# A change to a kernel

A Trainium2 kernel in raw Bass for eight cores. Each change is traced through the code before it is run; then its result is given, and at the end why.

## The inputs

From the reference program:

~~~python
D_MODEL = 1024
BATCH = 1
SEQ = 512
DEPTH = 1
N_META = 16
MLA_HEADS = 8
QK_NOPE_DIM = 128
QK_ROPE_DIM = 64
V_HEAD_DIM = 128
Q_LORA_RANK = 384
KV_LORA_RANK = 256
ROPE_THETA = 10000.0
Q_BLOCK = 128
SOFTMAX_SCALE = (QK_NOPE_DIM + QK_ROPE_DIM) ** -0.5
D_ATTN = MLA_HEADS * V_HEAD_DIM
SSM_HEADS = 16
SSM_HEAD_DIM = 64
SSM_GROUPS = 2
HEADS_PER_GROUP = SSM_HEADS // SSM_GROUPS
SSM_STATE = 128
SSM_CONV = 4
CHUNK = 128
D_SSM = SSM_HEADS * SSM_HEAD_DIM
D_XBC = D_SSM + 2 * SSM_GROUPS * SSM_STATE
D_MIX = D_ATTN + D_SSM
D_FF = 2816
FFN_CONV = 3
EPS = 1e-6
IN_SPLITS = (Q_LORA_RANK, KV_LORA_RANK, QK_ROPE_DIM, D_SSM, D_XBC, SSM_HEADS)
D_IN = sum(IN_SPLITS)
kernel_name = 'hymba_mla_ssd_convffn_layer'
_drawn_inputs = setup_inputs
def setup_inputs(seed: int = 0) -> dict:
    key = jax.random.key(seed)
    ks = jax.random.split(key, 26)
    f32 = jnp.float32
    def nrm(k, shape, scale):
        return scale * jax.random.normal(k, shape, f32)
    def gain(k, n):
        return 1.0 + 0.05 * jax.random.normal(k, (DEPTH, n), f32)
    dt0 = jnp.exp(jax.random.uniform(ks[17], (DEPTH, SSM_HEADS), f32, math.log(1e-3), math.log(1e-1)))
    return {
        'x': nrm(ks[0], (BATCH, SEQ, D_MODEL), 1.0),
        'meta_tokens': nrm(ks[1], (N_META, D_MODEL), 1.0),
        'norm_mix_pre': gain(ks[2], D_MODEL),
        'norm_mix_post': gain(ks[3], D_MODEL),
        'norm_ffn_pre': gain(ks[4], D_MODEL),
        'norm_ffn_post': gain(ks[5], D_MODEL),
        'w_in': nrm(ks[6], (DEPTH, D_MODEL, D_IN), D_MODEL ** -0.5),
        'q_a_norm': gain(ks[7], Q_LORA_RANK),
        'w_uq': nrm(ks[8], (DEPTH, Q_LORA_RANK, MLA_HEADS, QK_NOPE_DIM + QK_ROPE_DIM), Q_LORA_RANK ** -0.5),
        'kv_a_norm': gain(ks[9], KV_LORA_RANK),
        'w_ukv': nrm(ks[10], (DEPTH, KV_LORA_RANK, MLA_HEADS, QK_NOPE_DIM + V_HEAD_DIM), KV_LORA_RANK ** -0.5),
        'attn_out_norm': gain(ks[11], D_ATTN),
        'ssm_conv_w': nrm(ks[12], (DEPTH, SSM_CONV, D_XBC), SSM_CONV ** -0.5),
        'ssm_conv_b': nrm(ks[13], (DEPTH, D_XBC), 0.02),
        'ssm_dt_bias': dt0 + jnp.log(-jnp.expm1(-dt0)),
        'ssm_A_log': jnp.log(jax.random.uniform(ks[14], (DEPTH, SSM_HEADS), f32, 1.0, 16.0)),
        'ssm_D': 1.0 + 0.1 * jax.random.normal(ks[15], (DEPTH, SSM_HEADS), f32),
        'ssm_norm': gain(ks[16], D_SSM),
        'w_out': nrm(ks[18], (DEPTH, D_MIX, D_MODEL), D_MIX ** -0.5),
        'w_up': nrm(ks[19], (DEPTH, D_MODEL, 2 * D_FF), D_MODEL ** -0.5),
        'ffn_conv_w': nrm(ks[20], (DEPTH, FFN_CONV, 2 * D_FF), FFN_CONV ** -0.5),
        'ffn_conv_b': nrm(ks[21], (DEPTH, 2 * D_FF), 0.02),
        'w_down': nrm(ks[22], (DEPTH, D_FF, D_MODEL), D_FF ** -0.5),
    }
def setup_inputs(seed=0):
    import zlib
    import numpy as np
    out = dict(_drawn_inputs(seed))
    spreads = {}
    factors = {'ssm_conv_b': 3.247, 'ffn_conv_b': 3.312}
    for name, (base, spread) in spreads.items():
        noise = np.random.default_rng([zlib.crc32(name.encode()), seed]).standard_normal(out[name].shape)
        drawn = base * np.exp(spread * noise) if base else spread * noise
        out[name] = __import__('jax').numpy.asarray(drawn.astype(out[name].dtype))
    for name, factor in factors.items():
        out[name] = (out[name] * factor).astype(out[name].dtype)
    return out
~~~

## The kernel

This version passes the check below. Parts that the changes do not touch are left out, as marked.

~~~python
from contextlib import ExitStack
import concourse.bass as bass
import numpy as np
from concourse import mybir
F32 = mybir.dt.float32
F32R = mybir.dt.float32r
BF16 = mybir.dt.bfloat16
ALU = mybir.AluOpType
ACT = mybir.ActivationFunctionType
AX = mybir.AxisListType
P = 128
BANK = 512
CORES = 8
D, SEQ, META = 1024, 512, 16
TOK = META + SEQ
OWN = SEQ // CORES
HALO = 2
WIN = OWN + HALO
W0 = TOK - WIN
HALF = TOK // 2
KD = D // P
HEADS, NOPE, ROPE, DV = 8, 128, 64, 128
R_Q, R_KV = 384, 256
KQ, KKV = R_Q // P, R_KV // P
SCALE = float(NOPE + ROPE) ** -0.5
SH, SP, GROUPS, STATE, TAPS = 16, 64, 2, 128, 4
D_SSM = SH * SP
XT = D_SSM // P
# ... lines 29 to 31 left out
PAST = 4
KEYT = PAST + 1
D_FF, FTAPS = 2816, 3
KF = D_FF // P
CF = 2 * KF
UPC = KF // 2
ROWS = HEADS * WIN
RT = 5
RW = 106
CWIN = 70
# ... lines 42 to 51 left out
V_FW = V_CB + CT
V_FB = V_FW + FTAPS * CF
# ... lines 54 to 57 left out
STREAM = (
    [("kd", KD * 80, True), ("kv0", D, True), ("kv1", D, True)]
    + [(f"q{i}", 2 * R_Q, False) for i in range(4)]
# ... lines 61 to 68 stand in the diff
    + [block for c in range(UPC + 1) for block in
       [(f"up{4 * c + i}", D, False) for i in range(4) if c < UPC] + [(f"dn{2 * c - 2 + j}", D, False) for j in range(2) if c]]
)
AT = {name: i for i, (name, _, _) in enumerate(STREAM)}
SPLITS = [name for name, _, split in STREAM if split]
SPLIT_AT = {name: j for j, name in enumerate(SPLITS)}
SLOTS = 10
PARTS = 5
EXTRA = 14
FFN = AT["up0"]
X_PARTS = ((0, 1), (1, 2), (2, 4), (4, 6), (6, 8))
X_PART = [k0 for k0, k1 in X_PARTS for _ in range(k0, k1)]
def slot_at(i):
# ... lines 82 to 85 left out
    turn = (i - FFN - EXTRA) % (SLOTS + EXTRA)
# ... lines 87 to 91 left out
def layer(nc, x_t, x_win, weights, vectors, skip, gains, cos, sin, rope_win, score_mask, y_t):
    with ExitStack() as ctx:
        def sem(name):
            return ctx.enter_context(nc.semaphore(name))
        top = [(nc.sbuf_base + 63) // 64 * 64]
# ... lines 97 to 111 left out
        ones = fixed("ones", [P, P])
        after = fixed("after", [P, P])
        upto = fixed("upto", [WIN, WIN])
# ... lines 115 to 123 left out
        dtm = fixed("dt_past", [P, 2, PAST, SH])
        w_st = fixed("state_weights", [P, PAST, SH])
        acs = fixed("acs", [WIN, 2, SH])
        exp_a = fixed("exp_a", [SH, 1])
        rstd_kv = fixed("rstd_kv", [P, TOK])
        o_x = top[0]
        xhi = fixed("x_hi", [P, KD, TOK], F32R)
        xlo = fixed("x_lo", [P, KD, TOK], F32R)
        o_x_end = top[0]
        whi = [fixed(f"weights_hi_{i}", [P, D], F32R) for i in range(PARTS)]
        b_t = fixed("b_t", [P, GROUPS, TOK])
        c_t = fixed("c_t", [P, GROUPS, WIN])
        o_b_tok = top[0]
        b_tok = fixed("b_tok", [P, PAST, GROUPS * STATE])
        zs = fixed("z_silu", [P, XT, WIN])
        xpad = [fixed(f"xpad_{i}", [P, TAPS - 1 + TOK + 1]) for i in range(2)]
        conv = [fixed(f"conv_{i}", [P, TOK]) for i in range(2)]
        tanh_c = fixed("tanh_conv", [P, TOK])
        o_late = top[0]
# ... lines 143 to 145 left out
        o_ctw = top[0]
        ctw = fixed("c_decayed", [P, SH, WIN])
        gpost_rows = fixed("gain_post_rows", [KD, P])
        gpost = fixed("gain_post", [P, KD])
        sums = fixed("square_sums", [P, WIN])
        rstd_w = fixed("rstd_window", [P, 2, WIN])
        rstd_q = fixed("rstd_q", [P, WIN])
        rope_w = fixed("rope_window", [P, WIN])
        ones_r = fixed("ones_rounded", [WIN, P], F32R)
        da_hi = fixed("dt_a_hi", [WIN, SH], F32R)
        da_lo = fixed("dt_a_lo", [WIN, SH], F32R)
        acs_hi = nc.alloc_sbuf_tensor_at("acs_moving_hi", [WIN, SH, WIN], F32R, offset=o_ctw)
        acs_lo = nc.alloc_sbuf_tensor_at("acs_moving_lo", [WIN, SH, WIN], F32R, offset=o_b_tok)
        pool0 = top[0]
        POOL = 28
        def at(name, shape, off, dt=F32):
            assert off * TB + size(shape, dt) <= POOL * TB, name
            return nc.alloc_sbuf_tensor_at(name, shape, dt, offset=pool0 + int(off * TB))
        top[0] += POOL * TB
# ... lines 165 to 167 left out
        kvr = at("kv_raw", [P, KKV, TOK], 0)
        kvsq = at("kv_square", [P, KKV, TOK], 2)
# ... lines 170 to 177 left out
        o_lat = at("o_lat", [P, KKV, ROWS], 23)
# ... lines 179 to 184 left out
        kv_t = at("kv_t", [P, KKV, TOK], 12)
        kv_tok = at("kv_tok", [P, KEYT, R_KV], 14)
# ... lines 187 to 194 left out
        yg = at("y_gated", [P, XT, WIN], 2)
        ssm_t = at("ssm_t", [P, XT, WIN], 4)
        mix_n = at("mix_n", [P, KD, WIN], 1)
        x2g = at("x2_by_gain", [P, KD, WIN], 2)
        gain_b = at("gain_last", [P, D], 5)
        dec = at("decay", [WIN, SH, WIN], 26)
        skip_d = at("skip_diagonal", [WIN, SH, WIN], 7)
        xs_tok = at("xs_tok", [WIN, D_SSM], 18)
        state = at("state", [P, D_SSM], 20)
        off = [o_x]
        def late(name, shape, dt=F32):
            t = nc.alloc_sbuf_tensor_at(name, shape, dt, offset=off[0])
            off[0] += (size(shape, dt) + 63) // 64 * 64
# ... lines 208 to 213 left out
        h1_own = late("h1_own", [OWN, D])
# ... lines 215 to 226 left out
        probs_lo_end = nc.alloc_sbuf_tensor_at("probs_lo_end", [TOK - PAST * P, ROWS], F32R,
                                               offset=o_late + 4 * KEYT * R_KV)
        assert 4 * (KEYT * R_KV + ROWS) <= 2 * 4 * D
        wlo = [nc.alloc_sbuf_tensor_at(f"weights_lo_{i}", [P, D], F32R, offset=o) for i, o in enumerate(slots)]
        ps = ctx.enter_context(nc.psum_tensor("ps", [P, 8, BANK], F32))
# ... lines 232 to 244 left out
        s_evac = sem("tile_copied")
        s_dtx, s_dtl, s_dt, s_dtt, s_smt = (
            sem(n) for n in ("dt_biased", "dt_log", "dt_ready", "dt_turned", "dt_cols"))
        s_dtm, s_suf, s_wexp, s_wst = sem("dt_masked"), sem("decay_sums"), sem("decay_exps"), sem("state_weights")
        s_kswap, s_kpe = sem("k_pe_swapped"), sem("k_pe_ready")
        s_decm = sem("decays_times_cb")
        s_kvsq, s_kvss, s_rkv, s_kvt, s_kvturn, s_kvtok = (
            sem(n) for n in ("kv_squared", "kv_sums", "rstd_kv", "kv_t_ready", "kv_turned", "kv_tok_ready"))
        s_kpesw, s_kpe2, s_dahi = sem("k_pe_turned_halves"), sem("k_pe_both"), sem("dt_a_hi")
# ... lines 254 to 257 left out
        s_kvhi, s_kvlo, s_kthi, s_ktlo = sem("kv_hi"), sem("kv_lo"), sem("kv_tok_hi"), sem("kv_tok_lo")
        s_plo = sem("probs_lo")
        s_S, s_max, s_exp, s_P, s_T, s_pt = (
            sem(n) for n in ("scores_ready", "max_ready", "exps_ready", "probs_ready", "probs_turned", "probs_t"))
        s_ztanh, s_zs = sem("z_tanh"), sem("z_silu")
        s_ol, s_olc = sem("o_lat_done"), sem("o_lat_copied")
        s_xg, s_gpost = sem("x_window_normed"), sem("gain_post")
        s_osq, s_ocopy, s_osum, s_oss, s_rat, s_at = (
            sem(n) for n in ("o_squared", "o_copied", "o_squares_added", "o_square_sums", "rstd_attn", "attn_t"))
        s_conv, s_tanh, s_silu = sem("conv_done"), sem("conv_tanh"), sem("silu_ready")
# ... lines 268 to 271 left out
        s_amov, s_acsb, s_ctwe, s_ctw, s_seg, s_dect, s_decx, s_dec2, s_skipd, s_cb, s_M = (
            sem(n) for n in ("acs_moving", "acs_broadcast", "acs_exps", "c_decayed", "segments", "segments_subtracted",
# ... lines 274 to 288 left out
        def used(name):
            return s_used, AT[name] + 1
# ... lines 291 to 294 left out
        def pair(b, r=P, w=HALF):
            return ps[0:r, 2 * b:2 * b + 2, 0:w]
# ... lines 297 to 303 left out
        TILES = [("kd", 80, 0), ("kv0", P, 2), ("kv1", P, 4), ("B0", P, 0), ("B1", P, 6)] + \
                [(f"xs{m}", P, 2 - 2 * (m % 2)) for m in range(XT)]
        TILE = {name: n for n, (name, _, _) in enumerate(TILES)}
        BANK_OF = {name: b for name, _, b in TILES}
        CONVS = ["B0", "B1", "C0", "C1"] + [f"xs{m}" for m in range(XT)]
        CONV_CH = {"B0": XT, "B1": XT + 1, "C0": XT + 2, "C1": XT + 3} | {f"xs{m}": m for m in range(XT)}
        ST_SSQ, ST_RQ, ST_NM, ST_DEN, ST_RDEN, ST_LAST, ST_EPS = 0, 2, 4, 10, 16, 42, 60
        eps = stat[:, ST_EPS:ST_EPS + 1]
# ... lines 312 to 364 left out
            def step(ins):
                ins.then_inc(s_pool, 1)
                n[0] += 1
# ... lines 368 to 398 left out
        def _(act):
            sc = nc.scalar
            n = [0]
            def step(ins):
                ins.then_inc(s_act, 1)
                n[0] += 1
# ... lines 405 to 407 left out
            def upper_upto(last):
                while made[0] <= last:
                    j = made[0]
                    made[0] += 1
                    w = STREAM[AT[SPLITS[j]]][1]
                    act.wait_ge(*landed(SPLITS[j]))
                    if before(part_at, j):
                        act.wait_ge(s_used, AT[SPLITS[before(part_at, j)[-1]]] + 1)
                    sc.activation(whi[part_at(j)][:, 0:w], block_of(SPLITS[j]), ACT.Copy).then_inc(s_hi, 1)
# ... lines 417 to 424 left out
            def rstd_of_parts(dst, last, bias, bias_ready, squared, signal):
# ... lines 426 to 429 left out
                sc.activation(dst, dst, ACT.Exp, scale=-0.5).then_inc(signal, 1)
# ... lines 431 to 447 left out
            sc.activation(ones_r[:, :], ones[0:WIN, :], ACT.Copy).then_inc(s_xw, 1)
            sc.activation(xw[:, :, :], x32[:, :, W0:TOK], ACT.Copy).then_inc(s_xw, 1)
# ... lines 450 to 458 left out
            sc.activation(dt_b[:, :], dt_b[:, :], ACT.Ln, bias=1.0).then_inc(s_dtl, 1)
            for j in range(KKV):
                act.wait_ge(s_evac, TILE[f"kv{j}"] + 1)
# ... lines 462 to 466 left out
            sc.activation(smt[0:WIN, PAST, :], ps[0:WIN, 7, PAST * 48:KEYT * 48], ACT.Copy).then_inc(s_smt, 1)
            sc.activation(gpost[:, :], ps[:, 7, KEYT * 48:KEYT * 48 + KD], ACT.Copy).then_inc(s_gpost, 1)
# ... lines 469 to 471 left out
            sc.activation(two(kpe_t[ROPE:P, :]), ps[ROPE:P, 2:4, 0:HALF], ACT.Copy, scale=-1.0).then_inc(s_kpe2, 1)
# ... lines 473 to 475 left out
            sc.activation(w_st[:, :, :], ps[:, 7, 0:PAST * SH].rearrange("p (t h) -> p t h", h=SH), ACT.Exp)\
                .then_inc(s_wexp, 1)
            step(sc.activation(acs[:, 0, :], ps[0:WIN, 7, PAST * SH:KEYT * SH], ACT.Copy))
            sc.activation(acs[:, 1, :], ps[0:WIN, 7, PAST * SH:KEYT * SH], ACT.Exp).then_inc(s_wexp, 1)
            act.wait_ge(s_kvt, KKV)
            act.wait_ge(s_kpe, 1)
            act.wait_ge(s_ropew, 1)
            sc.activation(kv_hi[:, :, :], kv_t[:, :, :], ACT.Copy).then_inc(s_kvhi, 1)
# ... lines 484 to 490 stand in the diff
            act.wait_ge(*used("uk1"))
            for ct in range(KKV):
                sc.activation(two(qlat_hi[:, ct, :]), pair(2 + ct), ACT.Copy).then_inc(s_qlhi, 1)
            upper_upto(SPLIT_AT["B1"])
            def tanh_of(name, w=TOK):
                i = CONVS.index(name)
                act.wait_ge(s_conv, i + 1)
                if i:
                    act.wait_ge(s_silu, i)
                sc.activation(tanh_c[:, 0:w], conv[i % 2][:, 0:w], ACT.Tanh).then_inc(s_tanh, 1)
            def decays(half):
                act.wait_ge(s_dect, half + 1)
                h = slice(HG * half, HG * (half + 1))
                sc.activation(dec[:, h, :], dec[:, h, :], ACT.Exp).then_inc(s_decx, 1)
                act.wait_ge(s_acsb, half + 1)
                sc.activation(ctw[:, h, :].rearrange("p (b h) l -> p b (h l)", b=2), ps[:, 6:8, 0:4 * WIN], ACT.Exp)\
                    .then_inc(s_ctwe, 1)
            def turned(r):
# ... lines 509 to 512 left out
                sc.activation(probs_t[0:TOK - PAST * P, PAST, RW * r:RW * r + w], ps[0:TOK - PAST * P, 5, 0:w],
                              ACT.Copy).then_inc(s_pt, 1)
            for r in range(RT + 1):
                if r < RT:
# ... lines 517 to 520 left out
                    sc.activation(two(probs[r % 2][0:w, :]), pair((r + 1) % 2, w), ACT.Exp, scale=SCALE,
                                  bias=col(ST_NM + r, w), accum_out=col(ST_DEN + r, w)).then_inc(s_exp, 1)
                if r:
                    turned(r - 1)
                if r == 0:
                    tanh_of("B0")
                if r == 2:
                    tanh_of("B1")
                    act.wait_ge(s_kvtok, 1)
# ... lines 530 to 556 stand in the diff
            def xs_copies(m):
                act.wait_ge(s_xturn, m + 1)
                sc.activation(xs_tok[:, m * P:(m + 1) * P], ps[0:WIN, 5, 0:P], ACT.Copy).then_inc(s_xw_tok, 1)
            def state_copy(d):
                act.wait_ge(s_st, d + 1)
                sc.activation(state[:, 2 * d * P:2 * (d + 1) * P], ps[:, 6, 0:2 * P], ACT.Copy).then_inc(s_stc, 1)
            def square_y(g):
                act.wait_ge(s_yg, g + 1)
                t = slice(4 * g, 4 * g + 4)
                sc.activation(sq[1][:, t, :], yg[:, t, :], ACT.Square).then_inc(s_ysq, 1)
# ... lines 567 to 572 stand in the diff
                    sc.activation(b_tok[:, :, 0:STATE], ps[:, 4, :].rearrange("p (t c) -> p t c", c=P), ACT.Copy)\
                        .then_inc(s_btok, 1)
                    act.wait_ge(s_bturn, 2)
                    sc.activation(b_tok[:, :, STATE:], ps[:, 5, :].rearrange("p (t c) -> p t c", c=P), ACT.Copy)\
                        .then_inc(s_btok, 1)
                if 1 <= m <= XT:
# ... lines 579 to 585 left out
            for g in range(GROUPS):
# ... lines 587 to 589 left out
                sc.activation(rstd_w[:, g, :], rstd_w[:, g, :], ACT.Exp, scale=-0.5).then_inc(s_ry, 1)
            act.wait_ge(*used(f"out{2 * KD - 1}"))
# ... lines 592 to 598 left out
            sc.activation(sums[:, :], sums[:, :], ACT.Exp, scale=-0.5).then_inc(s_rpost, 1)
# ... lines 600 to 606 left out
            sc.activation(rstd_w[:, 0, :], rstd_w[:, 0, :], ACT.Exp, scale=-0.5).then_inc(s_rff, 1)
            sc.preload_act_table(ACT.Tanh)
            def value_tap(b):
                act.wait_ge(*used(f"up{4 * b + 3}"))
                if b >= 2:
                    act.wait_ge(s_actf, b - 1)
                w, bias = V_FW + 2 * CF + KF + 2 * b, V_FB + KF + 2 * b
                sc.activation(cv[b % 2][:, 2, :], ps[:, 2 + b % 2, 2:2 + OWN], ACT.Identity, scale=vec[:, w:w + 1],
                              bias=vec[:, bias:bias + 1]).then_inc(s_vtap, 1)
            for b in range(UPC):
# ... lines 617 to 622 left out
                sc.activation(th[b % 2][:, :, :], cv[b % 2][:, 0:2, :], ACT.Tanh).then_inc(s_fth, 1)
            sc.preload_act_table_set("natural_log_exp_and_others")
            done()
            act.wait_ge(*used(f"dn{KF - 1}"))
# ... lines 627 to 634 left out
        def _(dve):
            ve = nc.vector
            n = [0]
            def step(ins):
                ins.then_inc(s_dve, 1)
                n[0] += 1
# ... lines 641 to 643 left out
            def lower_upto(last):
                while made[0] <= last:
                    j = made[0]
                    made[0] += 1
                    w = STREAM[AT[SPLITS[j]]][1]
                    dve.wait_ge(s_hi, j + 1)
                    ve.tensor_tensor(lower_of(SPLITS[j]), block_of(SPLITS[j]),
                                     whi[part_at(j)][:, 0:w].bitcast(F32), ALU.subtract).then_inc(s_lo, 1)
# ... lines 652 to 656 left out
            def over_l(ap):
                return ap.unsqueeze(2).broadcast_to([WIN, SH, WIN])
            def over_h(ap):
                return ap.unsqueeze(1).broadcast_to([WIN, SH, WIN])
# ... lines 661 to 680 left out
            dve.wait_ge(*used("kd"))
            step(ve.tensor_tensor(two(dt_a[:, :]), ps[ROPE:80, 0:2, 0:HALF], two(rstd_b[ROPE:80, :]), ALU.mult))
            dve.wait_ge(s_xw, 2)
            ve.tensor_tensor(two(kraw[:, :]), pair(0, ROPE), two(rstd_b[0:ROPE, :]), ALU.mult).then_inc(s_evac, 1)
            done()
            ve.tensor_scalar(dt_a[:, :], dt_a[:, :], vec[0:SH, V_DTB:V_DTB + 1], None, ALU.add).then_inc(s_dtx, 1)
            ve.tensor_tensor(xg[:, :, :], xg[:, :, :], rstd_b[:, TOK - CWIN:TOK].unsqueeze(1).broadcast_to([P, KD, CWIN]),
                             ALU.mult).then_inc(s_xg, 1)
            dve.wait_ge(*used("kv0"))
            ve.tensor_tensor(two(kvr[:, 0, :]), pair(1), two(rstd_b[:, :]), ALU.mult).then_inc(s_evac, 1)
# ... lines 691 to 696 left out
            ve.tensor_scalar(sm[32:32 + SH, :], sm[0:SH, :], exp_a[:, 0:1], -1.0, ALU.mult, ALU.mult).then_inc(s_dt, 1)
            dve.wait_ge(s_tab, 16 * 6)
            step(ve.tensor_tensor(kpe_t[0:ROPE, :], kraw[:, :], cos_t[:, :], ALU.mult))
            dve.wait_ge(*used("kv1"))
            ve.tensor_tensor(two(kvr[:, 1, :]), pair(2), two(rstd_b[:, :]), ALU.mult).then_inc(s_evac, 1)
# ... lines 702 to 704 left out
            ve.tensor_tensor(kpe_t[0:ROPE, :], kpe_t[0:ROPE, :], ktmp[:, :], ALU.add).then_inc(s_kpe, 1)
            dve.wait_ge(*used("q3"))
# ... lines 707 to 712 left out
            ve.tensor_copy(da_hi[:, :], smt[0:WIN, PAST, 32:48]).then_inc(s_dahi, 1)
            dve.wait_ge(s_dahi, 1)
            ve.tensor_tensor(da_lo[:, :], smt[0:WIN, PAST, 32:48], da_hi[:, :].bitcast(F32), ALU.subtract).then_inc(s_dahi, 1)
# ... lines 716 to 726 left out
            dve.wait_ge(*used("uq1"))
# ... lines 728 to 731 left out
            for b in range(2):
                dve.wait_ge(*used(f"uq{2 * b + 2}"))
                ve.tensor_tensor(qnope[:, b * HALF:(b + 1) * HALF].rearrange("p (h q) -> p h q", q=WIN),
                                 ps[:, 2 + b, 0:HALF].rearrange("p (h q) -> p h q", q=WIN),
                                 over_heads(rstd_q[:, :], P, HEADS // 2), ALU.mult).then_inc(s_qnope, 1)
            lower_upto(SPLIT_AT["B0"])
            dve.wait_ge(s_kvhi, 1)
            dve.wait_ge(s_kvturn, 1)
            ve.tensor_tensor(kv_lo[:, :, :], kv_t[:, :, :], kv_hi[:, :, :].bitcast(F32), ALU.subtract).then_inc(s_kvlo, 1)
            for ct in range(KKV):
                dve.wait_ge(s_qlhi, ct + 1)
                ve.tensor_tensor(two(qlat_lo[:, ct, :]), pair(2 + ct), two(qlat_hi[:, ct, :].bitcast(F32)), ALU.subtract)\
                    .then_inc(s_qllo, 1)
            lower_upto(SPLIT_AT["B1"])
            dve.wait_ge(s_dahi, 2)
            for dst, src in ((acs_hi, da_hi), (acs_lo, da_lo)):
                ve.tensor_tensor(dst[:, :, :], over_h(upto[:, :]), over_l(src[:, :].bitcast(F32)), ALU.mult).then_inc(s_amov, 1)
            dve.wait_ge(s_wexp, 1)
            ve.tensor_tensor(w_st[:, :, :], w_st[:, :, :], dtm[:, 0, :, :], ALU.mult).then_inc(s_wst, 1)
            def convolve(name):
                i, b = CONVS.index(name), CONVS.index(name) % 2
                c = CONV_CH[name]
                window = name[0] == "C"
                if i >= 2:
                    dve.wait_ge(s_conv, i - 1)
                if window:
                    dve.wait_ge(*used("C1"))
                    w, src = WIN, ps[:, 6, int(name[1]) * CWIN + CWIN - WIN - TAPS + 1:(int(name[1]) + 1) * CWIN]
                else:
                    dve.wait_ge(*used(name))
                    w, src = TOK, xpad[b]
                    bank = BANK_OF[name]
                    ve.tensor_tensor(two(xpad[b][:, TAPS - 1:TAPS - 1 + TOK]), ps[:, bank:bank + 2, 0:HALF], two(rstd_b[:, :]),
                                     ALU.mult).then_inc(s_evac, 1)
                    if name in ("xs0", "xs1"):
                        step(ve.memset(xpad[b][:, 0:TAPS - 1], 0.0))
                        done()
                    dve.wait_ge(s_evac, TILE[name] + 1)
                if i >= 2:
                    dve.wait_ge(s_silu, i - 1)
                if i - 2 >= CONVS.index("xs0"):
                    dve.wait_ge(s_xturn, i - 2 - CONVS.index("xs0") + 1)
                cvt = conv[b][:, 0:w]
                def tap(t):
                    return vech[:, t * CT + c:t * CT + c + 1]
                step(ve.tensor_scalar(cvt, src[:, TAPS - 1:TAPS - 1 + w], tap(TAPS - 1), tap(TAPS),
                                      ALU.mult, ALU.add))
                for t in range(TAPS - 1):
                    done()
                    ins = ve.scalar_tensor_tensor(cvt, src[:, t:t + w], tap(t), cvt, ALU.mult, ALU.add)
                    if t < TAPS - 2:
                        step(ins)
                    else:
                        ins.then_inc(s_conv, 1)
            def silu(name):
                i = CONVS.index(name)
                w = WIN if name[0] == "C" else TOK
                dst = {"B": b_t, "C": c_t}[name[0]][:, int(name[1]), :] if name[0] in "BC" else conv[i % 2][:, :]
                dve.wait_ge(s_tanh, i + 1)
                ve.scalar_tensor_tensor(dst, tanh_c[:, 0:w], 1.0, conv[i % 2][:, 0:w], ALU.add, ALU.mult)\
                    .then_inc(s_silu, 1)
            def segments(half):
                h = slice(HG * half, HG * (half + 1))
                dve.wait_ge(s_seg, half + 1)
                dve.wait_ge(s_wexp, 2)
                ve.tensor_tensor(dec[:, h, :].rearrange("p (b h) l -> p b h l", b=2),
                                 ps[0:WIN, 6:8, 0:4 * WIN].rearrange("p b (h l) -> p b h l", l=WIN),
                                 acs[:, 0, h].rearrange("p (b h) -> p b h", b=2).unsqueeze(3)
                                 .broadcast_to([WIN, 2, 4, WIN]), ALU.subtract).then_inc(s_dect, 1)
            def decayed(g):
                h = slice(HG * g, HG * (g + 1))
                dve.wait_ge(s_ctwe, g + 1)
                dve.wait_ge(s_silu, CONVS.index("C1") + 1)
                ve.tensor_tensor(ctw[:, h, :], ctw[:, h, :], over_heads(c_t[:, g, :], P, HG), ALU.mult).then_inc(s_ctw, 1)
                dve.wait_ge(s_decx, g + 1)
                ve.tensor_tensor(dec[:, h, :], dec[:, h, :], smt[0:WIN, PAST, h].unsqueeze(2).broadcast_to([WIN, HG, WIN]),
                                 ALU.mult).then_inc(s_dec2, 1)
            def probs_lower(r):
# ... lines 810 to 812 left out
                ve.tensor_tensor(probs_lo[:, :, q], ps[:, 4, 0:PAST * w].rearrange("p (t q) -> p t q", q=w),
                                 probs_t[:, 0:PAST, q].bitcast(F32), ALU.subtract).then_inc(s_plo, 1)
                ve.tensor_tensor(probs_lo_end[:, q], ps[0:k, 5, 0:w], probs_t[0:k, PAST, q].bitcast(F32), ALU.subtract)\
                    .then_inc(s_plo, 1)
            convolve("B0")
            for r in range(RT):
                w = rows(r)
                dve.wait_ge(s_S, r + 1)
# ... lines 821 to 828 stand in the diff
                ve.tensor_scalar(probs[r % 2][0:w, :], probs[r % 2][0:w, :], col(ST_RDEN + r, w), None, ALU.mult)\
                    .then_inc(s_P, 1)
                if r:
                    probs_lower(r - 1)
                if r == 0:
                    silu("B0")
                if r == 1:
# ... lines 836 to 846 stand in the diff
                                     ALU.subtract).then_inc(s_ktlo, 1)
# ... lines 848 to 869 stand in the diff
                t = slice(4 * g, 4 * g + 4)
                dve.wait_ge(s_yps, g + 1)
                dve.wait_ge(s_zs, 1)
                ve.scalar_tensor_tensor(yg[:, t, :].rearrange("p t q -> p (t q)"), zs[:, t, :].rearrange("p t q -> p (t q)"),
# ... lines 874 to 880 left out
                                 ps[:, 4, :].rearrange("p (t h e) -> p t h e", h=2, e=SP), w, ALU.mult)\
                    .then_inc(s_xdte, 1)
# ... lines 883 to 890 stand in the diff
                        ve.tensor_tensor(attn_t[:, :, :], attn_t[:, :, :], over_tiles(rstd_w[:, 0, :], HEADS), ALU.mult)\
                            .then_inc(s_at, 1)
# ... lines 893 to 899 stand in the diff
                                     dec[:, :, :].rearrange("p (g h) l -> p g h l", g=GROUPS),
                                     ps[0:WIN, 7, 0:GROUPS * WIN].rearrange("p (g l) -> p g l", l=WIN).unsqueeze(2)
                                     .broadcast_to([WIN, GROUPS, HG, WIN]), ALU.mult).then_inc(s_decm, 1)
                if m == 2:
                    ve.tensor_tensor(skip_d[:, :, :], over_h(ident[0:WIN, 0:WIN]), over_l(skip_b[:, :]), ALU.mult)\
                        .then_inc(s_skipd, 1)
                if m == 4:
                    dve.wait_ge(s_skipd, 1)
                    dve.wait_ge(s_decm, 1)
                    ve.tensor_tensor(dec[:, :, :], dec[:, :, :], skip_d[:, :, :], ALU.add).then_inc(s_M, 1)
# ... lines 910 to 918 left out
            for g in range(GROUPS):
# ... lines 920 to 922 left out
                ve.tensor_tensor(ssm_t[:, t, :], yg[:, t, :], over_tiles(rstd_w[:, g, :], 4), ALU.mult).then_inc(s_ssm, 1)
# ... lines 924 to 931 left out
            for half in range(2):
# ... lines 933 to 935 left out
                ve.tensor_tensor(h1[:, t, :], mix_n[:, t, :], xw[:, t, :], ALU.add).then_inc(s_h1, 1)
# ... lines 937 to 941 left out
            for i in range(4):
                t = slice(2 * i, 2 * i + 2)
                ve.tensor_tensor(x2t[:, t, :], x2g[:, t, :], over_tiles(rstd_w[:, 0, :], 2), ALU.mult).then_inc(s_x2, 1)
            def ffn_chunk(b):
                dve.wait_ge(*used(f"up{4 * b + 3}"))
                if b >= 2:
                    dve.wait_ge(s_actf, b - 1)
                src, dst = (ps[:, 6 + b % 2, :], ps[:, 2 + b % 2, :]), cv[b % 2]
                for t in (2, 1, 0):
                    for i in (0, 1, 3) if t == 2 else range(4):
                        j = 2 * b + i % 2
                        if i < 2:
                            w, bias = vecf[:, t, j:j + 1], vecf[:, FTAPS, j:j + 1]
                        else:
                            w = vec[:, V_FW + t * CF + KF + j:V_FW + t * CF + KF + j + 1]
                            bias = vec[:, V_FB + KF + j:V_FB + KF + j + 1]
# ... lines 958 to 970 left out
            def gate(b):
                dst, out = cv[b % 2], act[:, 2 * b:2 * b + 2, :]
# ... lines 973 to 995 left out
        def _(pe):
            mm = nc.tensor.matmul
# ... lines 998 to 1001 left out
            def turn(out_ap, in_ap, k):
                return nc.tensor.transpose(out_ap, in_ap, ident[0:k, 0:k])
# ... lines 1004 to 1054 left out
            pe.wait_ge(s_evac, TILE["kv0"] + 1)
# ... lines 1056 to 1070 left out
            turn(ps[:, 7, KEYT * 48:KEYT * 48 + KD], gpost_rows[:, :], KD).then_inc(s_dtt, 1)
            pe.wait_ge(s_kvsq, KKV)
# ... lines 1073 to 1094 left out
            for i in range(5):
                pe.wait_ge(*landed(f"uq{i}"))
                for c in range(min(2, 9 - chunk)):
                    part, k = chunk // KQ, chunk % KQ
                    w = block_of(f"uq{i}")[:, c * BANK:(c + 1) * BANK]
                    if part == 0:
                        for h in range(HEADS):
                            for half in range(2):
                                ins = mm(ps[half * H:(half + 1) * H, 4 + h // 4, h % 4 * WIN:(h % 4 + 1) * WIN],
# ... lines 1104 to 1108 left out
                    if chunk == KQ:
                        dt_sums()
                        pe.wait_ge(s_kpe2, 1)
# ... lines 1112 to 1128 stand in the diff
                    h = 4 * i + hh
                    for ct in range(KKV):
                        for half in range(2):
                            w0 = hh * R_KV + ct * P + half * H
                            ins = mm(ps[half * H:(half + 1) * H, 4 + 2 * ct + i, hh * WIN:(hh + 1) * WIN],
# ... lines 1134 to 1153 left out
            def z_cols(k):
                pe.wait_ge(*landed(f"z{k}"))
                by_channels(6, block_of(f"z{k}"), xg[:, k, xwin], k == 0, k == KD - 1).then_inc(s_used, 1)
            def masked_segments(half):
                for b in range(2):
                    h = HG * half + 4 * b
                    mm(ps[0:WIN, 6 + b, 0:4 * WIN], ones_r[:, 0:WIN], acs_hi[:, h:h + 4, :], start=True, stop=False)
                    mm(ps[0:WIN, 6 + b, 0:4 * WIN], ones_r[:, 0:WIN], acs_lo[:, h:h + 4, :], start=False, stop=False)
                    ins = mm(ps[0:WIN, 6 + b, 0:4 * WIN], ident_bf[0:WIN, 0:WIN],
                             later_bf[:, :].unsqueeze(1).broadcast_to([WIN, 4, WIN]), start=False, stop=True)
                ins.then_inc(s_seg, 1)
            def sums_to_all(half):
                for b in range(2):
                    h = HG * half + 4 * b
                    mm(ps[:, 6 + b, 0:4 * WIN], ones_r[:, :], acs_hi[:, h:h + 4, :], start=True, stop=False)
                    ins = mm(ps[:, 6 + b, 0:4 * WIN], ones_r[:, :], acs_lo[:, h:h + 4, :], start=False, stop=True)
                ins.then_inc(s_acsb, 1)
            def state_c():
                for i in range(2):
                    pe.wait_ge(*landed(f"C{i}"))
                    for kk in range(4):
                        k = 4 * i + kk
                        ins = by_channels(6, block_of(f"C{i}")[:, kk * GROUPS * STATE:(kk + 1) * GROUPS * STATE], xg[:, k, :],
                                          k == 0, k == KD - 1, GROUPS)
                    ins.then_inc(s_used, 1)
            def turn_when_ready(r):
                pe.wait_ge(s_P, r + 1)
                if r:
                    pe.wait_ge(s_plo, 2 * r)
                turn_probs(r)
            tile("B0")
            pe.wait_ge(s_kvlo, 1)
            pe.wait_ge(s_qllo, KKV)
            scores(0)
            tile("B1")
# ... lines 1189 to 1234 stand in the diff
                w = block_of(f"uv{i}")
                for hh in range(4):
                    h = 4 * i + hh
                    for ct in range(KKV):
                        o = (hh * KKV + ct) * DV
                        for half in range(2):
                            ins = mm(ps[half * H:(half + 1) * H, 4 + i, hh * WIN:(hh + 1) * WIN], w[:, o + half * H:o + half * H + H],
# ... lines 1242 to 1247 stand in the diff
                    pe.wait_ge(s_xdte, m)
                    pe.wait_ge(s_xw_tok, m)
                else:
                    pe.wait_ge(s_btok, GROUPS)
                x = conv[CONVS.index(f"xs{m}") % 2]
                for t in range(PAST):
                    turn(ps[:, 4, t * P:(t + 1) * P], x[:, t * P:(t + 1) * P], P)
                turn(ps[0:WIN, 5, 0:P], x[:, win], P).then_inc(s_xturn, 1)
# ... lines 1256 to 1266 left out
            def y_cols(g):
                pe.wait_ge(s_stc, (g + 1) * (XT // 2 // GROUPS))
                pe.wait_ge(s_M, 1)
                pe.wait_ge(s_ctw, GROUPS)
                pe.wait_ge(s_xw_tok, (g + 1) * (XT // GROUPS))
# ... lines 1272 to 1281 left out
            def y_sums(g):
                pe.wait_ge(s_ysq, g + 1)
                for t in range(4):
                    ins = mm(ps[:, g, 0:WIN], ones[:, :], sq[1][:, 4 * g + t, :], start=t == 0, stop=t == 3)
                ins.then_inc(s_yss, 1)
            for m in range(XT):
                if m < 2:
                    pe.wait_ge(s_olc, 2 * KKV)
                else:
# ... lines 1291 to 1311 stand in the diff
                    y_cols(0)
            pe.wait_ge(s_at, 1)
            pe.wait_ge(s_evac, TILE["xs6"] + 1)
            for k in range(3):
                out_cols(k, attn_t[:, k, :])
            turn_values(XT - 1)
# ... lines 1318 to 1322 left out
            pe.wait_ge(s_evac, TILE["xs7"] + 1)
# ... lines 1324 to 1383 left out
def weight_blocks(w_in, w_uq, w_ukv, w_out, w_up, w_down):
# ... lines 1385 to 1392 left out
    state_c = k_tiles(wxbc[:, (XT + GROUPS) * P:])
# ... lines 1394 to 1436 left out
    for core in range(CORES):
# ... lines 1438 to 1464 left out
~~~

## The check

Each version is built for the chip and then run in the instruction-level simulator with its race detector on. The run must end, and the outputs must be finite and agree with the reference within bounds. A version can fail by a data race, a semaphore race, a deadlock, NaN or inf, wrong values, a read of memory that it has not written, or a refusal by the build. The simulator fills memory that was never written with NaN and refuses most reads of bytes that still belong to an earlier tile.

## Change 1, to the kernel above

~~~diff
--- before.py
+++ after.py
@@ -61,8 +61,8 @@
     + [(f"uq{i}", min(2, 9 - 2 * i) * BANK, False) for i in range(5)]
     + [(f"uk{i}", 4 * R_KV, False) for i in range(2)]
     + [("B0", D, True), ("B1", D, True)]
+    + [(f"z{k}", D, False) for k in range(KD)]
     + [("C0", D, False), ("C1", D, False)]
-    + [(f"z{k}", D, False) for k in range(KD)]
     + [(f"uv{i}", 4 * KKV * DV, False) for i in range(2)]
     + [(f"xs{m}", D, True) for m in range(XT)]
     + [(f"out{k}", D, False) for k in range(2 * KD)]
@@ -484,7 +484,7 @@
             act.wait_ge(s_kvturn, 1)
             for b in range(2):
                 step(sc.activation(kv_tok[:, 2 * b:2 * b + 2, :], ps[:, b, :].rearrange("p (t c) -> p t c", c=R_KV), ACT.Copy))
-            sc.activation(kv_tok[0:TOK - PAST * P, 4, :], ps[0:TOK - PAST * P, 6, 0:R_KV], ACT.Copy)\
+            sc.activation(kv_tok[0:TOK - PAST * P, 4, :], ps[0:TOK - PAST * P, 7, 0:R_KV], ACT.Copy)\
                 .then_inc(s_kvtok, 1)
             upper_upto(SPLIT_AT["B0"])
             sc.preload_act_table(ACT.Tanh)
@@ -530,27 +530,26 @@
                     sc.activation(kv_tok_hi[:, 0:PAST, :], kv_tok[:, 0:PAST, :], ACT.Copy).then_inc(s_kthi, 1)
                     sc.activation(kv_tok_hi[0:TOK - PAST * P, PAST, :], kv_tok[0:TOK - PAST * P, PAST, :], ACT.Copy)\
                         .then_inc(s_kthi, 1)
-                if r == 3:
-                    tanh_of("C0", WIN)
-                    tanh_of("C1", WIN)
-                    decays(0)
                 if r == 4:
-                    decays(1)
-            upper_upto(SPLIT_AT["xs0"])
-            act.wait_ge(*used("z7"))
-            sc.activation(zs[:, :, :].rearrange("p (a t) q -> p a (t q)", a=2), pair(3), ACT.Tanh, scale=0.5).then_inc(s_ztanh, 1)
+                    act.wait_ge(*used("z7"))
+                    sc.activation(zs[:, :, :].rearrange("p (a t) q -> p a (t q)", a=2), pair(3), ACT.Tanh, scale=0.5)\
+                        .then_inc(s_ztanh, 1)
+                    upper_upto(SPLIT_AT["xs0"])
+            tanh_of("C0", WIN)
+            tanh_of("C1", WIN)
+            sc.preload_act_table_set("natural_log_exp_and_others")
             upper_upto(SPLIT_AT["xs1"])
-            sc.preload_act_table_set("natural_log_exp_and_others")
-            for ct in range(KKV):
-                for h in range(2):
-                    act.wait_ge(s_ol, 2 * ct + h + 1)
-                    sc.activation(o_lat[:, ct, h * HALF:(h + 1) * HALF], ps[:, 2 * ct + h, 0:HALF], ACT.Copy)\
+            for h in range(2):
+                for ct in range(KKV):
+                    act.wait_ge(s_ol, 2 * h + ct + 1)
+                    sc.activation(o_lat[:, ct, h * HALF:(h + 1) * HALF], ps[:, 2 * h + ct, 0:HALF], ACT.Copy)\
                         .then_inc(s_olc, 1)
             act.wait_ge(*used("uv1"))
             sc.activation(sq[0][:, :, :].rearrange("p (a h) q -> p a (h q)", a=2), pair(2), ACT.Square).then_inc(s_osq, 1)
             upper_upto(SPLIT_AT["xs3"])
+            decays(0)
             act.wait_ge(s_oss, 1)
-            step(sc.activation(rstd_w[:, 0, :], ps[:, 6, 0:WIN], ACT.Ln, scale=1.0 / D, bias=eps))
+            step(sc.activation(rstd_w[:, 0, :], ps[:, 6, 4 * WIN:5 * WIN], ACT.Ln, scale=1.0 / D, bias=eps))
             done()
             sc.activation(rstd_w[:, 0, :], rstd_w[:, 0, :], ACT.Exp, scale=-0.5).then_inc(s_rat, 1)
             sc.preload_act_table(ACT.Tanh)
@@ -567,6 +566,8 @@
             for m in range(XT + 2):
                 if m < XT:
                     upper_upto(SPLIT_AT["xs0"] + min(XT - 1, m + 3))
+                    if m == 2:
+                        decays(1)
                     tanh_of(f"xs{m}")
                 if m == 0:
                     act.wait_ge(s_bturn, 1)
@@ -821,8 +822,6 @@
                 step(ve.tensor_reduce(col(ST_NM + r, w), pair((r + 1) % 2, w), AX.XY, ALU.max))
                 done()
                 ve.tensor_scalar(col(ST_NM + r, w), col(ST_NM + r, w), -SCALE, None, ALU.mult).then_inc(s_max, 1)
-                if r >= 3:
-                    segments(r - 3)
                 dve.wait_ge(s_exp, r + 1)
                 step(ve.reciprocal(col(ST_RDEN + r, w), col(ST_DEN + r, w)))
                 done()
@@ -836,11 +835,7 @@
                     convolve("B1")
                 if r == 2:
                     silu("B1")
-                    convolve("C0")
-                    convolve("C1")
                 if r == 3:
-                    silu("C0")
-                    silu("C1")
                     dve.wait_ge(s_kthi, 2)
                     k = TOK - PAST * P
                     ve.tensor_tensor(kv_tok_lo[:, 0:PAST, :], kv_tok[:, 0:PAST, :], kv_tok_hi[:, 0:PAST, :].bitcast(F32),
@@ -848,22 +843,24 @@
                     ve.tensor_tensor(kv_tok_lo[0:k, PAST, :], kv_tok[0:k, PAST, :], kv_tok_hi[0:k, PAST, :].bitcast(F32),
                                      ALU.subtract).then_inc(s_ktlo, 1)
                 if r == 4:
-                    decayed(0)
+                    dve.wait_ge(s_ztanh, 1)
+                    ve.scalar_tensor_tensor(zs[:, :, :].rearrange("p (a t) q -> p a (t q)", a=2),
+                                            zs[:, :, :].rearrange("p (a t) q -> p a (t q)", a=2), 1.0, pair(3),
+                                            ALU.add, ALU.mult).then_inc(s_zs, 1)
             probs_lower(RT - 1)
-            decayed(1)
+            convolve("C0")
+            convolve("C1")
             lower_upto(SPLIT_AT["xs0"])
-            dve.wait_ge(s_ztanh, 1)
-            ve.scalar_tensor_tensor(zs[:, :, :].rearrange("p (a t) q -> p a (t q)", a=2),
-                                    zs[:, :, :].rearrange("p (a t) q -> p a (t q)", a=2), 1.0, pair(3),
-                                    ALU.add, ALU.mult).then_inc(s_zs, 1)
-            lower_upto(SPLIT_AT["xs1"])
+            silu("C0")
+            silu("C1")
+            segments(0)
             dve.wait_ge(s_osq, 1)
             ve.tensor_tensor(attn_t[:, :, :].rearrange("p (a h) q -> p a h q", a=2),
                              pair(2).rearrange("p a (h q) -> p a h q", q=WIN),
                              vec[:, V_ATT:V_ATT + HEADS].rearrange("p (a h) -> p a h", a=2).unsqueeze(3)
                              .broadcast_to([P, 2, HEADS // 2, WIN]), ALU.mult).then_inc(s_ocopy, 1)
             ve.tensor_reduce(sums[:, :], sq[0][:, :, :].rearrange("p h q -> p q h"), AX.X, ALU.add).then_inc(s_osum, 1)
-            lower_upto(SPLIT_AT["xs3"])
+            lower_upto(SPLIT_AT["xs1"])
             def over_tiles(ap, n):
                 return ap.unsqueeze(1).broadcast_to([P, n, WIN])
             def gate_y(g):
@@ -883,8 +880,8 @@
             dve.wait_ge(s_wst, 1)
             for m in range(XT + 1):
                 if m < XT:
-                    lower_upto(SPLIT_AT["xs0"] + min(XT - 1, m + 3))
                     convolve(f"xs{m}")
+                    lower_upto(SPLIT_AT["xs0"] + min(XT - 1, m + 2))
                     if m == 1:
                         dve.wait_ge(s_rat, 1)
                         dve.wait_ge(s_ocopy, 1)
@@ -893,7 +890,12 @@
                     silu(f"xs{m}")
                 if m:
                     weigh(m - 1)
+                if m == 0:
+                    decayed(0)
+                if m == 1:
+                    segments(1)
                 if m == 3:
+                    decayed(1)
                     dve.wait_ge(s_cb, 1)
                     dve.wait_ge(s_dec2, GROUPS)
                     ve.tensor_tensor(dec[:, :, :].rearrange("p (g h) l -> p g h l", g=GROUPS),
@@ -1112,17 +1114,18 @@
                 ins.then_inc(s_used, 1)
             pe.wait_ge(s_kvt, KKV)
             pe.wait_ge(s_rq, 1)
+            pe.wait_ge(s_wexp, 2)
             for t in range(KEYT):
                 w = key_rows(t)
                 for j in range(KKV):
                     c = (t % 2) * R_KV + j * P
-                    ins = turn(ps[0:w, t // 2 if t < PAST else 6, c:c + P], kv_t[:, j, t * P:t * P + w], P)
+                    ins = turn(ps[0:w, t // 2 if t < PAST else 7, c:c + P], kv_t[:, j, t * P:t * P + w], P)
             ins.then_inc(s_kvturn, 1)
             pe.wait_ge(s_qpe, 1)
-            pe.wait_ge(s_kvtok, 1)
-            pe.wait_ge(s_wexp, 2)
             for i in range(2):
                 pe.wait_ge(s_qnope, i + 1)
+                if i:
+                    pe.wait_ge(s_kvtok, 1)
                 pe.wait_ge(*landed(f"uk{i}"))
                 w = block_of(f"uk{i}")
                 for hh in range(4):
@@ -1189,46 +1192,43 @@
             pe.wait_ge(s_evac, TILE["B0"] + 1)
             scores(1)
             turn_when_ready(0)
+            pe.wait_ge(s_evac, TILE["B1"] + 1)
+            for k in range(3):
+                z_cols(k)
             pe.wait_ge(s_exp, 1)
             scores(2)
             turn_when_ready(1)
-            pe.wait_ge(s_evac, TILE["B1"] + 1)
-            state_c()
+            for k in range(3, 6):
+                z_cols(k)
             pe.wait_ge(s_exp, 2)
             scores(3)
             turn_when_ready(2)
-            pe.wait_ge(s_conv, CONVS.index("C1") + 1)
-            pe.wait_ge(s_amov, 2)
-            masked_segments(0)
+            for k in range(6, KD):
+                z_cols(k)
             pe.wait_ge(s_exp, 3)
             scores(4)
-            pe.wait_ge(s_dect, 1)
-            sums_to_all(0)
             turn_when_ready(3)
-            pe.wait_ge(s_ctwe, 1)
-            masked_segments(1)
-            pe.wait_ge(s_dect, 2)
-            sums_to_all(1)
-            pe.wait_ge(s_ctwe, 2)
-            for k in range(4):
-                z_cols(k)
-            turn_when_ready(4)
-            for k in range(4, KD):
-                z_cols(k)
-            pe.wait_ge(s_plo, 2 * RT)
-            pe.wait_ge(s_ktlo, 2)
-            pe.wait_ge(s_exp, RT)
-            for ct in range(KKV):
-                for h in range(2):
+            def latent_out(h):
+                for ct in range(KKV):
                     for t in range(KEYT):
                         k = key_rows(t)
-                        out = ps[:, 2 * ct + h, 0:HALF]
+                        out = ps[:, 2 * h + ct, 0:HALF]
                         c, q = slice(ct * P, (ct + 1) * P), slice(h * HALF, (h + 1) * HALF)
                         lower = probs_lo[:, t, q] if t < PAST else probs_lo_end[:, q]
                         mm(out, kv_tok_hi[0:k, t, c], probs_t[0:k, t, q], start=t == 0, stop=False)
                         mm(out, kv_tok_hi[0:k, t, c], lower, start=False, stop=False)
                         ins = mm(out, kv_tok_lo[0:k, t, c], probs_t[0:k, t, q], start=False, stop=t == KEYT - 1)
                     ins.then_inc(s_ol, 1)
+            pe.wait_ge(s_exp, 4)
+            pe.wait_ge(s_plo, 2 * 3)
+            pe.wait_ge(s_ktlo, 2)
+            latent_out(0)
+            turn_when_ready(4)
+            pe.wait_ge(s_zs, 1)
+            state_c()
+            pe.wait_ge(s_exp, RT)
+            pe.wait_ge(s_plo, 2 * RT)
+            latent_out(1)
             for i in range(2):
                 pe.wait_ge(s_olc, 2 * KKV - 1 + i)
                 pe.wait_ge(*landed(f"uv{i}"))
@@ -1242,6 +1242,9 @@
                                      o_lat[:, ct, h * WIN:(h + 1) * WIN], start=ct == 0 and hh == 0,
                                      stop=ct == KKV - 1 and hh == 3)
                 ins.then_inc(s_used, 1)
+            pe.wait_ge(s_conv, CONVS.index("C1") + 1)
+            pe.wait_ge(s_amov, 2)
+            masked_segments(0)
             def turn_values(m):
                 pe.wait_ge(s_silu, CONVS.index(f"xs{m}") + 1)
                 if m:
@@ -1291,21 +1294,29 @@
                     pe.wait_ge(s_evac, TILE[f"xs{m}"] - 1)
                 tile(f"xs{m}")
                 if m == 0:
+                    pe.wait_ge(s_dect, 1)
+                    sums_to_all(0)
                     pe.wait_ge(s_osum, 1)
-                    pe.wait_ge(s_zs, 1)
-                    mm(ps[:, 6, 0:WIN], ones[:, :], sums[:, :], start=True, stop=True).then_inc(s_oss, 1)
+                    mm(ps[:, 6, 4 * WIN:5 * WIN], ones[:, :], sums[:, :], start=True, stop=True).then_inc(s_oss, 1)
                     pe.wait_ge(s_ocopy, 1)
                     for g in range(GROUPS):
                         for t in range(PAST):
                             ins = turn(ps[:, 4 + g, t * P:(t + 1) * P], b_t[:, g, t * P:(t + 1) * P], P)
                         ins.then_inc(s_bturn, 1)
+                if m == 1:
+                    pe.wait_ge(s_ctwe, 1)
+                    pe.wait_ge(s_rat, 1)
+                    masked_segments(1)
                 if m == 2:
-                    pe.wait_ge(s_zs, 1)
+                    pe.wait_ge(s_dect, 2)
+                    sums_to_all(1)
+                if m:
+                    turn_values(m - 1)
+                if m == 2:
+                    pe.wait_ge(s_ctwe, 2)
                     for g in range(GROUPS):
                         ins = mm(ps[0:WIN, 7, g * WIN:(g + 1) * WIN], b_t[:, g, win], c_t[:, g, :], start=True, stop=True)
                     ins.then_inc(s_cb, 1)
-                if m:
-                    turn_values(m - 1)
                 if m >= 3 and m % 2:
                     past_state((m - 3) // 2)
                 if m == XT - 1:
~~~

### Trace

**Step 1. Hunks.**
- STREAM: z0..z7 go ahead of C0, C1.
- ACT kv_tok tail: read from bank 7, not 6.
- ACT loop: C0/C1 tanh and both `decays` leave; z tanh enters at r == 4, with `upper_upto(xs0)`. `o_lat` is read from bank 2h+ct; `decays(0)` precedes the `s_oss` wait; `s_oss` data moves to bank 6, columns 264..329.
- ACT xs loop: `decays(1)` at m == 2.
- DVE: `segments`, `decayed`, C convolutions and silus move later; the zs gate moves to r == 4; `lower_upto` calls shift.
- PE prologue: `s_wexp` 2 before the kv turns; `s_kvtok` only before i = 1.
- PE middle: z_cols among the scores, `latent_out(h)`, state_c after `s_zs`, `masked_segments(0)` after uv.
- PE xs loop: sums, segments half 1 and cb placed at m = 0, 1, 2.

**Step 2. Does the stream order starve a slot?** xs0 now has z0..z7, C0, C1, uv0, uv1 (12 blocks) after z0's index. If the ten slots rotate plainly, xs0 replaces z2, consumed before scores(2). `slot_at` is left out in part. ACT's r == 4 `upper_upto` therefore has its block without needing `turned(4)`. The split order is unchanged; xs0 is split 5 and follows kd in the parts if they rotate by five. No cycle shows.

**Step 3. Is bank 7 free for the last kv turn?** Bank 7 held the decay sums. ACT reads them for `w_st` and `acs`, and the second `s_wexp` increment is on the last of those. PE waits `s_wexp` 2 before turning. Uk output goes to banks 4+2ct+i: i = 0 touches 4 and 6, i = 1 touches 5 and 7, and `if i: pe.wait_ge(s_kvtok, 1)` guards bank 7. Reader and writer agree on 7.

**Step 4. z_cols in banks 6 and 7 during scores.** Scores use pair((r+1)%2), that is banks 0..3; turns use 4 and 5, as ACT and `probs_lower` read them. B1 sits in 6 and 7, and PE waits `TILE["B1"] + 1` before z0. z7 precedes scores(4). ACT's r = 4 tanh waits `used("z7")`, DVE waits `s_ztanh`, and state_c waits `s_zs` before rewriting bank 6. That part is ordered.

**Step 5. latent_out.** ROWS = 528, HALF = 264, RW = 106. Half 0 needs query columns 0..263, held by r = 0, 1, 2 (to 317). `s_plo` ≥ 6 is exactly those three. Its banks 0 and 1 last held scores(3); `s_exp` ≥ 4 frees them. Half 1 uses banks 2 and 3 after `s_exp` 5 and `s_plo` 10. ACT's order h then ct matches the 2h+ct+1 counts. For turn(4): PE needs `s_P` 5 and `s_plo` 8; DVE's `probs_lower(3)` needs `turned(3)`, which ACT does before its z tanh. No cycle.

**Step 6. The new place for the attention square sum.** At m = 0 PE runs:
`sums_to_all(0)` (banks 6 and 7, columns 0..263, increment `s_acsb`),
`pe.wait_ge(s_osum, 1)`,
`mm(ps[:, 6, 4 * WIN:5 * WIN], ones[:, :], sums[:, :], ...)`.
ACT runs `decays(0)`: it waits `s_dect` 1, exponentiates dec, waits `s_acsb` 1, then reads `ps[:, 6:8, 0:4 * WIN]`. Can the PE write to bank 6 overlap that read? Columns are disjoint (264..329 against 0..263), so no bytes clash. But all 128 partitions of bank 6 are involved on both sides, and the Trainium skill's page on PSUM says a PE write against a ScalarE read in one bank and quadrant collides whatever the address. What orders them? `s_osum` comes from DVE's reduction of sq[0], issued after segments(0); it has no tie to ACT's exponential. `s_ctwe` 1 is first waited at m == 1. The reverse direction has none either: ACT waits `s_oss` only after `decays(0)`. As `s_osum` does not depend on the exps, the write can follow the sums at once while ACT reads. Nothing orders this pair: a bank conflict.

**Step 7. Segments half 1.** At m == 1 PE waits `s_ctwe` 1 and `s_rat` 1, so banks 6 and 7 are free of the first exps and of the square sums. The banks are in order there. The moving operands remain: do acs_hi and acs_lo still live?
- acs_hi lies at o_ctw, 16·66·4 = 4224 bytes, the same as ctw. `decays(0)` and `decayed(0)` write heads 0..7, PE reads 8..15. Disjoint.
- acs_lo lies at `offset=o_b_tok`, 4224 bytes. b_tok is 4·256·4 = 4096 bytes.

**Step 8. b_tok against acs_lo.** In the xs loop at m == 0, ACT waits `s_bturn` 1 and copies into `b_tok[:, :, 0:STATE]`: bytes 0..511, 1024..1535, 2048..2559, 3072..3583. Heads 8..15 of acs_lo are bytes 2112..4223. PE reads them in `masked_segments(1)` at m == 1, whose waits are `s_ctwe` and `s_rat`, both signalled earlier on ACT than the copy. PE's `s_btok` wait is in turn_values(0), after that matmul in PE order. So the copy and the read are unordered: a second race. `sums_to_all(1)` at m == 2 comes after `s_btok` GROUPS and reads b values for certain. The removed block did both halves before the B turns.

**Step 9. zs against acs_lo.** zs is allocated after b_tok, at o_b_tok + 4096 given 64-byte alignment. acs_lo's last 128 bytes (head 15, l = 34..65) overlap zs tile 0. The r == 4 tanh now writes zs before any segments matmul. That access is ordered through `s_zs`, but the value is wrong: gate values of order one enter head 15's exponents.

**Step 10. Remaining places.** state_c writes bank 6 columns 0..139; both C convolutions finish before `masked_segments(0)` by `s_conv` C1+1. cb goes to bank 7 after `s_ctwe` 2, so decays(1) has read it. DVE's segments(0) wait is met by PE after uv, and uv needs nothing later from DVE. ACT's decays(0) needs xs0's tile on PE, whose lower half DVE issues ahead of segments(0). No deadlock appears.

**Step 11. Weighing.** The values of steps 8 and 9 would be wrong on every schedule. Before that, the run meets unordered accesses: the bank 6 write beside ACT's read at m = 0, then the b_tok copy against the acs_lo read at m = 1. With the race detector on, these should be reported during the run, before outputs are compared. The forecast is a data race.

Verdict before the run: it fails with a data race (chance of passing: 4 in 100).

### Result

The version failed with a data race.

~~~text
PsumBankConflict: PSUM bank conflict (core 0): Activation READ(ps) and the earlier PE WRITE(ps) both use PSUM bank 6, partitions 0-31, and nothing orders them: the earlier instruction is PE instruction #872 and engine Activation is only synchronized with PE instructions through #871.
Prior Instruction I-2481 :  PE Matmult wait:S[o_squares_added]>=1 out=[dt.float32@ps_set+3336:[[4096, 128], [1, 66]]] in=[dt.float32@square_sums_94_set:[[66, 128], [1, 66]], dt.float32@ones_54_set:[[128, 128], [1, 128]]] start_tensor_calc=True stop_tensor_calc=True tile_size=(128, 128) tile_position=(0, 0)  update:S[o_square_sums]++1
Current Instruction I-642 : ACT Activation wait:S[acs_broadcast]>=1 out=[dt.float32@c_decayed_91_set:[[1056, 128], [1, 528]]] in=[dt.float32@ps_set+3072:[[4096, 128], [512, 2], [1, 264]], 0, 1, 0] func=ActivationFunctionType.Exp  update:S[acs_exps]++1
~~~

## Trying a fix

Step 6 found it: PE #872, the square sum at ps+3336, shares bank 6 with ACT's exponential from +3072; `s_ctwe` must reach 1 first. Steps 8 and 9 hold too: heads 8 to 15 of `acs_lo` must leave `b_tok` and `zs`; likely idle `rstd_kv` has 2112 bytes.

~~~diff
--- before.py
+++ after.py
@@ -126,4 +126,5 @@
         acs = fixed("acs", [WIN, 2, SH])
         exp_a = fixed("exp_a", [SH, 1])
+        o_rkv = top[0]
         rstd_kv = fixed("rstd_kv", [P, TOK])
         o_x = top[0]
@@ -156,5 +157,6 @@
         da_lo = fixed("dt_a_lo", [WIN, SH], F32R)
         acs_hi = nc.alloc_sbuf_tensor_at("acs_moving_hi", [WIN, SH, WIN], F32R, offset=o_ctw)
-        acs_lo = nc.alloc_sbuf_tensor_at("acs_moving_lo", [WIN, SH, WIN], F32R, offset=o_b_tok)
+        acs_lo = [nc.alloc_sbuf_tensor_at(f"acs_moving_lo_{i}", [WIN, SH // GROUPS, WIN], F32R, offset=o)
+                  for i, o in enumerate((o_b_tok, o_rkv))]
         pool0 = top[0]
         POOL = 28
@@ -746,6 +748,9 @@
             lower_upto(SPLIT_AT["B1"])
             dve.wait_ge(s_dahi, 2)
-            for dst, src in ((acs_hi, da_hi), (acs_lo, da_lo)):
-                ve.tensor_tensor(dst[:, :, :], over_h(upto[:, :]), over_l(src[:, :].bitcast(F32)), ALU.mult).then_inc(s_amov, 1)
+            ve.tensor_tensor(acs_hi[:, :, :], over_h(upto[:, :]), over_l(da_hi[:, :].bitcast(F32)), ALU.mult).then_inc(s_amov, 1)
+            for half in range(2):
+                ve.tensor_tensor(acs_lo[half][:, :, :], upto[:, :].unsqueeze(1).broadcast_to([WIN, HG, WIN]),
+                                 da_lo[:, HG * half:HG * (half + 1)].bitcast(F32).unsqueeze(2)
+                                 .broadcast_to([WIN, HG, WIN]), ALU.mult).then_inc(s_amov, 1)
             dve.wait_ge(s_wexp, 1)
             ve.tensor_tensor(w_st[:, :, :], w_st[:, :, :], dtm[:, 0, :, :], ALU.mult).then_inc(s_wst, 1)
@@ -1162,5 +1167,5 @@
                     h = HG * half + 4 * b
                     mm(ps[0:WIN, 6 + b, 0:4 * WIN], ones_r[:, 0:WIN], acs_hi[:, h:h + 4, :], start=True, stop=False)
-                    mm(ps[0:WIN, 6 + b, 0:4 * WIN], ones_r[:, 0:WIN], acs_lo[:, h:h + 4, :], start=False, stop=False)
+                    mm(ps[0:WIN, 6 + b, 0:4 * WIN], ones_r[:, 0:WIN], acs_lo[half][:, 4 * b:4 * b + 4, :], start=False, stop=False)
                     ins = mm(ps[0:WIN, 6 + b, 0:4 * WIN], ident_bf[0:WIN, 0:WIN],
                              later_bf[:, :].unsqueeze(1).broadcast_to([WIN, 4, WIN]), start=False, stop=True)
@@ -1170,5 +1175,5 @@
                     h = HG * half + 4 * b
                     mm(ps[:, 6 + b, 0:4 * WIN], ones_r[:, :], acs_hi[:, h:h + 4, :], start=True, stop=False)
-                    ins = mm(ps[:, 6 + b, 0:4 * WIN], ones_r[:, :], acs_lo[:, h:h + 4, :], start=False, stop=True)
+                    ins = mm(ps[:, 6 + b, 0:4 * WIN], ones_r[:, :], acs_lo[half][:, 4 * b:4 * b + 4, :], start=False, stop=True)
                 ins.then_inc(s_acsb, 1)
             def state_c():
@@ -1244,5 +1249,5 @@
                 ins.then_inc(s_used, 1)
             pe.wait_ge(s_conv, CONVS.index("C1") + 1)
-            pe.wait_ge(s_amov, 2)
+            pe.wait_ge(s_amov, 3)
             masked_segments(0)
             def turn_values(m):
@@ -1298,4 +1303,5 @@
                     sums_to_all(0)
                     pe.wait_ge(s_osum, 1)
+                    pe.wait_ge(s_ctwe, 1)
                     mm(ps[:, 6, 4 * WIN:5 * WIN], ones[:, :], sums[:, :], start=True, stop=True).then_inc(s_oss, 1)
                     pe.wait_ge(s_ocopy, 1)
~~~

The square sum now follows the first exponentials, which need only `sums_to_all(0)`, already issued, so no cycle arises. Heads 0 to 7 of `acs_lo` are last read before the B turns; heads 8 to 15 no longer touch `b_tok` or `zs`. `s_amov` reaches 3, matching its wait. The risk is a left-out late use of `rstd_kv`, or another hidden fault among the moved instructions; a pass remains more likely. Chance of passing: 77 in 100.

The patched version passed the check.

The run confirms the patched version as a whole, in the simulator; it was not run on a chip. The `s_ctwe` wait cures the bank conflict. It also holds back the B turns behind it, which write banks 4 and 5 and do not need the exponentials. "need only `sums_to_all(0)`" is false: they also need `s_dect` 1 and ACT's earlier work. Reusing `rstd_kv` guessed at left-out lines; no run tested it, or the `acs_lo` split, alone.

## Why change 1 failed

The rule, from the PSUM page, goes by bank and quadrant: a PE write after an engine's read in the same bank and quadrant must be ordered after that read has completed, by a wait on the read's own increment or on a later one that follows from it. Here the read's own increment is on `s_ctwe`. `s_osum` comes from a DVE reduction that does not depend on the exponential. In the first kernel `pe.wait_ge(s_ctwe, 2)` stood before the z columns and the square sum. It also put both halves' reads of `acs_lo` before the z tanh and the B turns.

A chip can be harmed: the page measured PE writes against ScalarE reads at disjoint columns as `PSUM_COLLISION`, mostly with wrong reads, when the accesses overlap in time. That overlap here is not run.

The trace in hindsight. The forecast was right. Step 6 decided it, down to columns 264..329. Step 2 rests on left-out `slot_at` lines ("If the ten slots rotate plainly") and on a guess about the parts. The failing run confirms only step 6, since it stopped there. Steps 8 and 9 recount correctly (4224 against 4096 bytes; heads 8..15 from byte 2112; head 15, l = 34..65). The patched version removes both overlaps together with the bank conflict, so its pass agrees with those two steps but does not show that either would have failed a run.

To carry over. When an access is moved beside another engine's access to the same PSUM bank and quadrant, find the chain of waits that orders one after the other's completion, directly or through a third engine; disjoint columns do not separate them.
